# A change to a kernel

A Trainium2 kernel in raw Bass. Each change is traced through the code before it is run; then its result is given, and at the end why.

## The inputs

From the reference program:

~~~python
D_MODEL = 1024
BATCH = 1
SEQ = 1024
DEPTH = 1
DEC_BATCH = 8
DEC_SEQ = 4
PAST_LEN = 8192
PAGE_SIZE = 128
H_A = 4
DV_A = D_MODEL // H_A
DK_A = DV_A // 2
QK_A = H_A * DK_A
CONV_W = 4
H_B = 4
DV_B = D_MODEL // H_B
DK_B = DV_B // 2
QK_B = H_B * DK_B
GLA_RANK = 16
GLA_TAU = 16.0
CHUNK = 64
D_FF = ((8 * D_MODEL // 3 + 255) // 256) * 256
EPS = 1e-6
SPLIT_SIZES = (2 * QK_A, H_A * DV_A, H_A * DV_A, H_A, H_A,
               QK_B, QK_B, H_B * DV_B, H_B * DV_B, GLA_RANK,
               D_MODEL, D_MODEL)
N_IN = 2 * QK_A + 2 * H_A * DV_A + 2 * H_A + 2 * QK_B + 2 * H_B * DV_B + GLA_RANK + 2 * D_MODEL
kernel_name = "hybrid_mlstm_gla_adaln_step"
_drawn_inputs = setup_inputs
def setup_inputs(seed: int = 0) -> dict:
    key = jax.random.key(seed)
    ks = jax.random.split(key, 32)
    nrm = jax.random.normal
    D = D_MODEL
    inp = {}
    inp["x_prompt"] = nrm(ks[0], (BATCH, SEQ, D), jnp.float32)
    inp["x_sample"] = nrm(ks[1], (DEC_BATCH, DEC_SEQ, D), jnp.float32)
    inp["state_conv"] = nrm(ks[2], (DEPTH, DEC_BATCH, CONV_W - 1, 2 * QK_A), jnp.float32)
    inp["state_C"] = 0.1 * nrm(ks[3], (DEPTH, DEC_BATCH, H_A, DK_A, DV_A), jnp.float32)
    inp["state_n"] = nrm(ks[4], (DEPTH, DEC_BATCH, H_A, DK_A), jnp.float32)
    inp["state_m"] = 0.5 * nrm(ks[5], (DEPTH, DEC_BATCH, H_A), jnp.float32)
    inp["state_S"] = (DK_B ** -0.5) * nrm(ks[6], (DEPTH, DEC_BATCH, H_B, DK_B, DV_B), jnp.float32)
    inp["c_prompt"] = nrm(ks[7], (BATCH, D), jnp.float32)
    inp["c_sample"] = nrm(ks[8], (DEC_BATCH, D), jnp.float32)
    inp["g_norm1"] = 1.0 + 0.05 * nrm(ks[9], (DEPTH, D), jnp.float32)
    inp["g_norm2"] = 1.0 + 0.05 * nrm(ks[10], (DEPTH, D), jnp.float32)
    inp["w_ada"] = 0.5 * D ** -0.5 * nrm(ks[11], (DEPTH, D, 6 * D), jnp.float32)
    inp["b_ada"] = 0.02 * nrm(ks[12], (DEPTH, 6 * D), jnp.float32)
    inp["w_in"] = D ** -0.5 * nrm(ks[13], (DEPTH, D, N_IN), jnp.float32)
    inp["conv_w"] = 0.5 * nrm(ks[14], (DEPTH, CONV_W, 2 * QK_A), jnp.float32)
    inp["conv_b"] = 0.02 * nrm(ks[15], (DEPTH, 2 * QK_A), jnp.float32)
    inp["b_igate"] = 0.1 * nrm(ks[16], (DEPTH, H_A), jnp.float32)
    inp["b_fgate"] = jnp.linspace(3.0, 6.0, H_A, dtype=jnp.float32)[None, :] + 0.1 * nrm(ks[17], (DEPTH, H_A), jnp.float32)
    inp["g_head_a"] = 1.0 + 0.05 * nrm(ks[18], (DEPTH, H_A, DV_A), jnp.float32)
    inp["w_alpha"] = GLA_RANK ** -0.5 * nrm(ks[19], (DEPTH, GLA_RANK, QK_B), jnp.float32)
    inp["b_alpha"] = 2.0 + 0.1 * nrm(ks[20], (DEPTH, QK_B), jnp.float32)
    inp["g_head_b"] = 1.0 + 0.05 * nrm(ks[21], (DEPTH, H_B, DV_B), jnp.float32)
    inp["w_out"] = D ** -0.5 * nrm(ks[22], (DEPTH, D, D), jnp.float32)
    inp["w_ffn_gate"] = D ** -0.5 * nrm(ks[23], (DEPTH, D, D_FF), jnp.float32)
    inp["w_ffn_up"] = D ** -0.5 * nrm(ks[24], (DEPTH, D, D_FF), jnp.float32)
    inp["w_ffn_down"] = D_FF ** -0.5 * nrm(ks[25], (DEPTH, D_FF, D), jnp.float32)
    inp["g_final"] = 1.0 + 0.05 * nrm(ks[26], (D,), jnp.float32)
    return inp
def setup_inputs(seed=0):
    import zlib
    import numpy as np
    out = dict(_drawn_inputs(seed))
    spreads = {}
    factors = {'g_head_a': 7.318, 'g_head_b': 5.242, 'g_norm2': 3.851}
    for name, (base, spread) in spreads.items():
        noise = np.random.default_rng([zlib.crc32(name.encode()), seed]).standard_normal(out[name].shape)
        drawn = base * np.exp(spread * noise) if base else spread * noise
        out[name] = __import__('jax').numpy.asarray(drawn.astype(out[name].dtype))
    for name, factor in factors.items():
        out[name] = (out[name] * factor).astype(out[name].dtype)
    return out
~~~

## The kernel

This version passes the check below. Parts that the changes do not touch are left out, as marked.

~~~python
from contextlib import ExitStack
import concourse.bass as bass
from concourse import mybir
F32 = mybir.dt.float32
F32R = mybir.dt.float32r
BF16 = mybir.dt.bfloat16
U8 = mybir.dt.uint8
ALU = mybir.AluOpType
ACT = mybir.ActivationFunctionType
P = 128
D = 1024
KC = D // P
SEQ = 1024
NSEQ, SLEN = 8, 4
NS = NSEQ * SLEN
T = SEQ + NS
NC = SEQ // P
NT = NC + 1
# ... lines 19 to 57 left out
LEVELS = [64, 32, 16, 8, 4, 2, 1]
NL = len(LEVELS) + 1
# ... lines 60 to 82 left out
def mid(ap, n):
    return ap.unsqueeze(1).to_broadcast([ap.shape[0], n, ap.shape[1]])
def setup_phase(nc, g, a):
    with ExitStack() as ctx:
        sb = lambda n, s, d=F32: ctx.enter_context(nc.sbuf_tensor(n, s, d))
        sem = lambda n: ctx.enter_context(nc.semaphore(n))
# ... lines 89 to 99 left out
        ssq = sb("ssq", [P, NT])
# ... lines 101 to 113 left out
        NB = 4
        bank = lambda u: g.ps[u % NB]
        SMALLB, ADAB = g.ps[4], g.ps[5]
        O_V, O_C, O_N, O_S = 0, P, P + KC * NCOND, P + KC * NCOND + NSEQ * H
        def cols(q):
            return (q * 4 * P, 4 * P) if q < 2 else (SEQ, NS)
        with nc.Block() as block:
# ... lines 121 to 145 left out
            def _(pool):
# ... lines 147 to 168 left out
                for l, hs in enumerate(LEVELS):
                    n = P // (2 * hs)
                    v = lmf[:, l, :].rearrange("s (n w) -> s n w", w=2 * hs)[:, :, hs:2 * hs]
                    st.link(pool.memset(v, 1.0))
                    keep(v, 0, [[-2 * hs, n], [0, hs]], 1)
                    keep(v, hs - 1, [[2 * hs, n], [0, hs]], -1)
                st.link(pool.tensor_copy(lmf[:, NL - 1, :], g.ident[:, :]))
                st.link(pool.tensor_copy(g.lmask[:, :, :], lmf[:, :, :]))
                st.link(pool.memset(g.reset[:, :], 1.0))
                st.link(pool.memset(g.reset[:, 0:SEQ].rearrange("p (c t) -> p c t", t=P)[:, :, 0:1], 0.0))
                st.link(pool.memset(g.reset[:, SEQ:T].rearrange("p (b t) -> p b t", t=SLEN)[:, :, 0:1], 0.0))
                pool.memset(g.nout[:, :], 0.0).then_inc(s_const, 1)
                for u, (k, q) in enumerate(units):
                    c0, n = cols(q)
# ... lines 183 to 186 left out
            def _(pe):
# ... lines 188 to 196 left out
                for k in range(KC):
                    if O_S + (k + 1) * m > 512:
                        raise ValueError("the small transposes outgrow their bank")
# ... lines 200 to 211 left out
                for u, (k, q) in enumerate(units):
                    if u >= NB:
                        pe.wait_ge(s_ht, u - NB + 1)
                    for t in range(4 * q, min(4 * q + 4, NT)):
                        n = P if t < NC else NS
                        last = pe.transpose(bank(u)[:, (t - 4 * q) * P:(t - 4 * q) * P + n], xs[0:n, t, k * P:(k + 1) * P],
# ... lines 218 to 220 left out
            def _(act):
                act.wait_ge(s_x, 32)
                act.wait_ge(s_t, 1)
                for t in range(NT):
# ... lines 225 to 227 left out
                    act.activation(junk[0:n, :], xs[0:n, t, :], ACT.Square, accum_out=ssq[0:n, t:t + 1]).then_inc(s_ssq, 1)
                act.wait_ge(s_t, 2)
                act.activation(rstd[:, :], ssq[:, :], ACT.Sqrt).then_inc(s_sqrt, 1)
                for u, (k, q) in enumerate(units):
                    c0, n = cols(q)
# ... lines 233 to 235 left out
            def _(dve):
                st = Steps(dve, s_dve)
                dve.memset(ssq[:, :], 1.0).then_inc(s_t, 1)
# ... lines 239 to 246 left out
                dve.tensor_scalar(ssq[:, :], ssq[:, :], 1.0 / D, EPS, ALU.mult, ALU.add).then_inc(s_t, 1)
                dve.wait_ge(s_sqrt, 1)
                st.link(dve.reciprocal(ssq[:, :], rstd[:, :]))
                for t in range(NT):
                    n = P if t < NC else NS
                    dve.tensor_scalar(xs[0:n, t, :], xs[0:n, t, :], ssq[0:n, t:t + 1], None, ALU.mult).then_inc(s_xn, 1)
                dve.wait_ge(s_adau, KC)
                st.link(dve.tensor_tensor(g.ada[:, 0:2 * KC, :], ADAB[:, 0:2 * KC * NCOND].rearrange("p (n c) -> p n c", c=NCOND),
                                          bc(g.vec[:, 0:2 * KC].unsqueeze(2), NCOND), ALU.add))
                st.link(dve.scalar_tensor_tensor(am[:, :, :], g.ada[:, KC:2 * KC, :], 1.0,
                                                 bc(g.vec[:, V_G1:V_G1 + KC].unsqueeze(2), NCOND), ALU.add, ALU.mult))
                for u, (k, q) in enumerate(units):
# ... lines 259 to 261 left out
                    if q < 2:
                        dve.tensor_scalar(tmp[:, u % NTMP, :], bank(u)[:, :], am[:, k, 0:1], g.ada[:, k, 0:1],
                                          ALU.mult, ALU.add).then_inc(s_ht, 1)
                    else:
                        v = tmp[:, u % NTMP, 0:NS].rearrange("p (b r) -> p b r", r=SLEN)
                        st.link(dve.tensor_tensor(v, bank(u)[:, 0:NS].rearrange("p (b r) -> p b r", r=SLEN),
                                                  bc(am[:, k, 1:NCOND].unsqueeze(2), SLEN), ALU.mult))
                        dve.tensor_tensor(v, v, bc(g.ada[:, k, 1:NCOND].unsqueeze(2), SLEN), ALU.add).then_inc(s_ht, 1)
# ... lines 270 to 278 left out
AT_SLOT = {
    "S": [("rows", 6), ("conv_q", 14), ("silu_q", 17), ("vt0", 19), ("rows_t", 21), ("conv_k", 24), ("silu_k", 28), ("vt1", 29)],
    "A": [("select", 0), ("decay", 1), ("scores", 4), ("interq", 6), ("keys", 8), ("masked", 9), ("vt0", 14), ("vt1", 26)]
    + [(s, 11 + 2 * n) for n, s in enumerate(CHAIN)] + [("sample_out", 28)] + [(s, 29 + n) for n, s in enumerate(SAMPLE)]
    + [("gate0", 37), ("norm", 39), ("turn0", 44), ("gate1", 47), ("turn1", 47)],
    "B": [("alpha", 0), ("sums", 2)] + [(f"level{l}", 4 + 3 * l) for l in range(NL)] + [("keys", 27), ("masked", 28)]
    + [("conv_q", 6), ("silu_q", 10), ("vt0", 14), ("conv_k", 18), ("silu_k", 22), ("vt1", 26), ("gate_r0", 30), ("gate_r1", 42)]
    + [(s, 29 + n) for n, s in enumerate(CHAIN)] + [("sample_out", 37)] + [(s, 38 + n // 3) for n, s in enumerate(SAMPLE)]
    + [("gate0", 37), ("norm", 42), ("turn0", 46), ("gate1", 47), ("turn1", 47)],
}
for _w in "AB":
    AT_SLOT[_w] += [(f"ada_load{q}", 12 * q) for q in range(4)] + [(f"ada{q}", 12 * q + 9) for q in range(4)]
AT_SLOT["L"] = sorted([(s, {"gate_r0": 6, "gate0": 12, "gate_r1": 18, "gate1": 23, "norm": 23, "turn0": 23, "turn1": 23}.get(s, n // 2))
                       for s, n in AT_SLOT["B"] if s not in ("conv_q", "conv_k", "silu_q", "silu_k", "vt0", "vt1")],
# ... lines 293 to 299 stand in the diff
        out.append(("piece", s // 6, s // 3 % 2, s % 3))
        out += [(n,) for n, at in stages if at == s]
    assert len([x for x in out if len(x) == 1]) == len(stages)
    return out
TIMELINE = {w: timeline(w) for w in TILES}
USE = {w: {} for w in TILES}
NUSE = {}
for _w in TILES:
    _n = 0
    for _x in TIMELINE[_w]:
        if len(_x) == 1 and _x[0] in USES:
            USE[_w][_x[0]] = _n
            _n += USES[_x[0]]
    NUSE[_w] = _n
BEGUN = 1
NRB = 4
# ... lines 316 to 341 left out
def mixer_phase(nc, g, a, loops=True):
    with ExitStack() as ctx:
        sb = lambda n, s, d=F32: ctx.enter_context(nc.sbuf_tensor(n, s, d))
        sem = lambda n: ctx.enter_context(nc.semaphore(n))
# ... lines 346 to 350 left out
        K = [sb("k_a", [P, T]), sb("k_b", [P, T])]
# ... lines 352 to 355 left out
        G = sb("gate", [P, 2, T])
        TG = sb("gate_t", [P, T])
        AT = sb("scores_t", [P, T])
        QD = sb("q_decayed", [P, T])
        KD = sb("k_decayed", [P, NT * P])
        TA = sb("temp_a", [P, T])
        TB = sb("temp_b", [P, T])
# ... lines 363 to 368 left out
        cols = sb("gate_cols", [P, NT, 3 * H])
# ... lines 370 to 377 left out
        me = sb("m_ends", [H, 4, 2 * NC])
        ssq = sb("head_ssq", [P, NT])
        den = sb("head_den", [P, NT])
        ms = sb("head_ms", [P, NT])
# ... lines 382 to 403 left out
        s_d, s_E, s_qe, s_ke, s_at0 = sem("level_diff"), sem("level_exp"), sem("level_q"), sem("level_k"), sem("scores_zeroed")
# ... lines 405 to 439 left out
        def wait_use(e, w, i, n):
            e.wait_ge(s_full, uses_before(w, i, n)[0] + 1)
        def apart(e):
            e.nop(nofuse=True)
        def wait_read_use(e, w, i, n):
            e.wait_ge(s_free[n % NRB], uses_before(w, i, n)[1] + 1)
        def wait_read(e, w, i, stage):
            wait_read_use(e, w, i, USE[w][stage] + USES[stage] - 1)
        RB = lambda n: g.ps[4 + n % NRB]
        free = lambda n: s_free[n % NRB]
# ... lines 450 to 455 stand in the diff
            body("S", 0)
            if loops:
                with engine.Fori(0, H - 1) as i:
                    body("A", i)
                    body("B", i)
            else:
                for i in range(H - 1):
                    body("A", i)
                    body("B", i)
            body("A", H - 1)
            body("L", H - 1)
        with nc.Block() as block:
            @block.sync
            def _(sp):
# ... lines 470 to 493 left out
                def window(w, i):
                    for x in TIMELINE[w]:
# ... lines 496 to 500 left out
                        elif x[0].startswith("ada_load"):
# ... lines 502 to 505 left out
                            if q == 0:
                                sp.wait_ge(s_sts, BEGUN + two(w, i, 32))
                                apart(sp)
# ... lines 509 to 517 left out
                        elif x[0] == "rows_t":
                            sp.wait_ge(s_rows, 1)
                            sp.dma_start(a["m_p"][0].rearrange("o h -> h o"), me[:, 1, NC - 1:NC], allow_slow_non_contiguous=True).then_inc(s_small, 16)
                            sp.dma_start(a["m_s"][0].rearrange("b h -> h b"), me[:, 1, NC:2 * NC], allow_slow_non_contiguous=True).then_inc(s_small, 16)
# ... lines 522 to 529 left out
            def _(pe):
# ... lines 531 to 546 left out
                def window(w, i):
                    hd = 1 if isB(w) else 0
                    vw = DV if isB(w) else VX
                    q, k, v = Q[hd], K[hd], V[hd]
                    def use(n):
                        wait(pe, free(n), uses_before(w, i, n)[1])
                        return RB(n)
                    def full(ins):
                        ins.then_inc(s_full, 1)
                    def scores(n, kk, qq, samples=True):
                        for b in range(2):
                            bank = use(n + b)
                            for c in range(4 * b, 4 * b + 4):
                                last = pe.matmul(bank[:, (c % 4) * P:(c % 4 + 1) * P], kk[:, c * P:(c + 1) * P],
                                                 qq[:, c * P:(c + 1) * P], start=True, stop=True)
                            full(last)
                        if samples:
                            bank = use(n + 2)
                            apart(pe)
                            full(pe.matmul(bank[0:NS, 0:NS], kk[:, SEQ:T], qq[:, SEQ:T], start=True, stop=True))
                    def turned(n, src):
                        for b in range(2):
                            bank = use(n + b)
                            for c in range(4 * b, 4 * b + 4):
                                last = pe.transpose(bank[:, (c % 4) * P:(c % 4 + 1) * P], src[:, c * P:(c + 1) * P], g.ident[:, :])
                            full(last)
                        full(pe.transpose(use(n + 2)[0:NS, 0:P], src[:, SEQ:T], g.ident[:, :]))
                    for x in TIMELINE[w]:
# ... lines 575 to 579 left out
                        if name == "rows_t":
                            pe.wait_ge(s_rows, 1)
                            for b in range(2):
                                bank = use(n + b)
                                for c in range(4 * b, 4 * b + 4):
                                    last = pe.transpose(bank[:, (c % 4) * P:(c % 4) * P + 68], G[0:68, 0, c * P:(c + 1) * P],
                                                        g.ident[0:68, 0:68])
                                full(last)
                            full(pe.transpose(use(n + 2)[0:NS, 0:68], G[0:68, 0, SEQ:T], g.ident[0:68, 0:68]))
# ... lines 589 to 591 left out
                        elif name == "decay":
                            pe.wait_ge(s_sel, i + 1)
                            for b, (c0, m) in enumerate(PARTS):
                                last = pe.matmul(use(n + b)[:, 0:m], g.ones[0:H, :], TB[0:H, c0:c0 + m], start=True, stop=True)
                                if b < 2:
                                    full(last)
                            full(pe.matmul(RB(n + 2)[:, NS:NS + 2 * NC], g.ones[0:H, :], wcs[:, :], start=True, stop=True))
                        elif name == "scores":
                            pe.wait_ge(s_silu, i * 2 + 2)
                            scores(n, k, q)
                        elif name == "interq":
                            for b, (c0, m) in enumerate(PARTS):
                                full(pe.matmul(use(n + b)[:, 0:m], g.ones[32:32 + H, :], TB[32:32 + H, c0:c0 + m], start=True, stop=True))
                        elif name == "keys":
                            if isB(w):
                                pe.wait_ge(s_kt, i + 1)
                                turned(n, TB)
                            else:
                                turned(n, k)
                        elif name == "alpha":
                            pe.wait_ge(s_wah, i + 1)
                            for b, (c0, m) in enumerate(PARTS):
                                full(pe.matmul(use(n + b)[:, 0:m], walh[64:64 + RANK, :], rows[64:64 + RANK, c0:c0 + m], start=True, stop=True))
                        elif name.startswith("level"):
                            l = int(name[5:])
# ... lines 617 to 623 stand in the diff
                            c = CHAIN.index(name)
                            if c == 0:
                                wait_read(pe, w, i, "keys")
                                wait_read(pe, w, i, f"level{NL - 1}" if isB(w) else "scores")
                                if isB(w):
                                    pe.wait_ge(s_qd, i + 1)
                                else:
                                    wait_read(pe, w, i, "interq")
                            full(pe.matmul(use(n)[:, 0:vw], KD[:, c * P:(c + 1) * P], v[:, c, 0:vw], start=True, stop=True))
                            bank = use(n + 1)
                            last = pe.matmul(bank[:, 0:vw], AT[:, c * P:(c + 1) * P], v[:, c, 0:vw], start=True, stop=(c == 0))
                            if c:
                                wait_read_use(pe, w, i, USE[w][CHAIN[c - 1]])
                                last = pe.matmul(bank[:, 0:vw], QD[:, c * P:(c + 1) * P], SS[:, (c - 1) % 2, 0:vw], start=False, stop=True)
                            full(last)
                        elif name == "sample_out":
                            pe.wait_ge(s_km, two(w, i) + 1)
                            pe.wait_ge(s_stl, two(w, i, 16) + 16)
                            bank = use(n)
                            apart(pe)
                            pe.matmul(bank[0:NS, 0:vw], AT[0:NS, SEQ:T], v[0:NS, NC, 0:vw], start=True, stop=False)
                            for b in range(NSEQ):
                                last = pe.matmul(bank[0:NS, 0:vw], QM[:, b, :], ST[:, b, 0:vw], start=False, stop=(b == NSEQ - 1))
                            full(last)
                        elif name in SAMPLE:
                            b = SAMPLE.index(name)
                            full(pe.matmul(use(n)[:, 0:vw], TB[0:NS, b * P:(b + 1) * P], v[0:NS, NC, 0:vw], start=True, stop=True))
                        elif name in ("turn0", "turn1"):
                            j = int(name[4])
                            pe.wait_ge(s_hn, two(w, i) + 1)
                            for b in range(2):
                                bank = use(n + b)
                                for c in range(4 * b, 4 * b + 4):
                                    last = pe.transpose(bank[:, (c % 4) * P:(c % 4 + 1) * P], v[:, c, j * P:(j + 1) * P], g.ident[:, :])
                                full(last)
                            bank = use(n + 2)
                            apart(pe)
                            full(pe.transpose(bank[:, 0:NS], HS[0:NS, j * P:(j + 1) * P], g.ident[0:NS, 0:NS]))
                        elif name.startswith("ada") and name[3] != "_":
                            m = two(w, i, 4) + int(name[3])
                            pe.wait_ge(s_adl, m * 16 + 16)
                            bank = use(n)
                            for kc in range(KC):
                                last = pe.matmul(bank[:, 0:NCOND], wad[:, kc, :], g.cT[:, kc, :], start=(kc == 0), stop=(kc == KC - 1))
                            full(last)
                run(pe, None, window)
            @block.scalar
            def _(act):
# ... lines 672 to 676 left out
                def evacuate(w, i, l, c):
# ... lines 678 to 684 left out
                    cut = SEQ - c0 if last_c else n
# ... lines 686 to 698 left out
                    elif name in ("q", "k"):
                        last = act.activation((Q if name == "q" else K)[1][:, c0:c0 + n], src, ACT.Copy,
# ... lines 701 to 703 left out
                    elif name[0] == "o":
# ... lines 705 to 711 left out
                        last = act.activation(G[:, j, c0:c0 + n], src, ACT.Tanh, scale=0.5)
# ... lines 713 to 723 left out
                def window(w, i):
# ... lines 725 to 727 left out
                    for x in TIMELINE[w]:
# ... lines 729 to 738 left out
                        if name == "rows":
                            act.wait_ge(s_r1, 1)
                            act.activation(TB[0:H, :], TB[0:H, :], ACT.Exp).then_inc(s_r2, 1)
                            act.wait_ge(s_r2, 1)
                            act.activation(TB[0:H, :], TB[0:H, :], ACT.Ln, bias=1.0).then_inc(s_r2, 1)
                            act.wait_ge(s_r3, 1)
                            act.activation(rows[32:32 + H, :], TB[0:H, :], ACT.Exp)
                            act.activation(G[32:32 + H, 0, :], VS[0:H, :], ACT.Exp)
                            act.activation(wcr[:, :], me[:, 3, :], ACT.Exp)
                            act.activation(G[64:64 + H, 0, :], TA[0:H, :], ACT.Exp, scale=-1.0).then_inc(s_rows, 1)
# ... lines 749 to 752 left out
                        elif name in ("vt0", "vt1"):
                            j = int(name[2])
                            dst = V[0 if w in "SB" else 1]
                            for b in range(2):
                                wait_use(act, w, i, n + b)
                                act.activation(dst[:, 4 * b:4 * b + 4, j * P:(j + 1) * P],
                                               RB(n + b)[:, :].rearrange("p (c d) -> p c d", d=P), ACT.Copy).then_inc(free(n + b), 1)
                            wait_use(act, w, i, n + 2)
                            act.activation(dst[0:NS, NC, j * P:(j + 1) * P], RB(n + 2)[0:NS, 0:P], ACT.Copy).then_inc(free(n + 2), 1)
                        elif name == "decay":
                            act.wait_ge(s_warg, i + 1)
                            act.activation(TA[:, 0:SEQ], TA[:, 0:SEQ], ACT.Exp)
                            act.activation(TA[0:NS, SEQ:T], TA[0:NS, SEQ:T], ACT.Exp).then_inc(s_wexp, 1)
                        elif name == "alpha":
                            for b, (c0, m) in enumerate(PARTS):
                                wait_use(act, w, i, n + b)
                                last = act.activation(QD[:, c0:c0 + m], RB(n + b)[:, 0:m], ACT.Copy)
                                last.then_inc(free(n + b), 1)
                            act.wait_ge(s_nab, i + 1)
                            act.activation(TB[:, :], TB[:, :], ACT.Exp).then_inc(s_ln, 1)
                            act.wait_ge(s_ln, i * 2 + 1)
                            act.activation(TB[:, :], TB[:, :], ACT.Ln, bias=1.0).then_inc(s_ln, 1)
                        elif name == "sums":
                            level_exp(act, w, i, 0)
                        elif name.startswith("level"):
                            l = int(name[5:])
                            if l + 1 < NL - 1:
                                level_exp(act, w, i, l + 1)
                            elif l == NL - 1:
                                act.wait_ge(s_d, i * NL + NL)
                                act.activation(TB[:, :], TB[:, :], ACT.Exp, scale=1.0 / TAU)
                                act.activation(TA[:, :], TA[:, :], ACT.Exp, scale=1.0 / TAU).then_inc(s_E, 1)
                        elif name == "keys" and isB(w):
                            for b in range(2):
                                wait_use(act, w, i, n + b)
                                act.activation(KD[:, 512 * b:512 * b + 512], RB(n + b)[:, :], ACT.Copy).then_inc(free(n + b), 1)
                            wait_use(act, w, i, n + 2)
                            act.activation(KD[0:NS, SEQ:SEQ + P], RB(n + 2)[0:NS, 0:P], ACT.Copy).then_inc(free(n + 2), 1)
                        elif name in CHAIN or name == "sample_out":
# ... lines 792 to 796 left out
                            act.activation(dst, RB(u)[0:m, 0:vw], ACT.Copy).then_inc(s_hc, 1)
                            act.wait_ge(s_hc, two(w, i, NT) + (c + 1))
                            act.activation(RB(u)[0:m, 0:DV], RB(u)[0:m, 0:DV], ACT.Square,
                                           accum_out=ssq[0:m, c:c + 1]).then_inc(free(u), 1)
                        elif name == "norm":
                            act.wait_ge(s_ms, BEGUN + two(w, i) + 1)
                            act.activation(ms[:, :], ms[:, :], ACT.Sqrt).then_inc(s_sq, 1)
                def level_exp(act, w, i, l):
                    hs = LEVELS[l]
                    top = T if hs <= SLEN // 2 else SEQ
                    act.wait_ge(s_d, i * NL + (l + 1))
                    e = TB[:, 0:top].rearrange("p (n w) -> p n w", w=2 * hs)
                    act.activation(e[:, :, hs:2 * hs], e[:, :, hs:2 * hs], ACT.Exp, scale=1.0 / TAU)
                    act.activation(e[:, :, 0:hs], e[:, :, 0:hs], ACT.Exp, scale=-1.0 / TAU).then_inc(s_E, 1)
                run(act, None, window)
            @block.gpsimd
# ... lines 813 to 819 stand in the diff
                    _, s, _, before = half(w, i, l, h)
                    r = half(w, i, l, h)[0]
                    pool.wait_ge(s_hi, before + 1)
                    wait(pool, s_used, before - (SPL - 1))
                    pool.tensor_tensor(Wl[:, s], raw[:, r], Wh[:, s].bitcast(F32), ALU.subtract).then_inc(s_lo, 1)
                pool.nop().then_inc(s_sum, BEGUN)
                split_lo("S", 0, 0, 0)
                def window(w, i):
                    hd = 1 if isB(w) else 0
                    for x in TIMELINE[w]:
# ... lines 830 to 835 left out
                        name = x[0]
                        n = USE[w].get(name)
                        if name.startswith("level") and int(name[5:]) < NL - 1:
                            l = int(name[5:])
                            if l == 0:
                                wait_use(pool, w, i, USE[w]["alpha"])
                                apart(pool)
                                pool.memset(AT[:, :], 0.0).then_inc(s_at0, 1)
                            else:
# ... lines 845 to 851 stand in the diff
                                pool.wait_ge(s_qd, i + 1)
                            else:
                                wait_read(pool, w, i, "interq")
                            pool.tensor_tensor(QM[:, :, :], mid(QD[:, SEQ:T], NSEQ), g.seqrow[:, :, :], ALU.mult)
                            pool.tensor_tensor(TB[0:NS, 0:SEQ].rearrange("p (b d) -> p b d", b=NSEQ), mid(KD[0:NS, SEQ:SEQ + P], NSEQ),
                                               bc(g.seqcol[:, :].unsqueeze(2), P), ALU.mult).then_inc(s_km, 1)
                        elif name in ("turn0", "turn1") and isB(w):
                            j = int(name[4])
                            wait_read(pool, w, i, name)
                            pool.tensor_tensor(M[:, j, :], M[:, j, :], G[:, j, :], ALU.add).then_inc(s_sum, 1)
                run(pool, None, window)
            @block.vector
            def _(dve):
# ... lines 865 to 869 left out
                def conv(kt):
# ... lines 871 to 873 left out
                    dve.tensor_copy(g.pk[:, bass.ds(kt, 1), 0:W4 - 1].rearrange("p k j -> p (k j)"), Z[:, SEQ:ZP])
# ... lines 875 to 878 left out
                    for j in range(1, W4):
                        ins = dve.scalar_tensor_tensor(CV[:, 0:ZO], Z[:, j:j + ZO], col(V_CW + j * KC), CV[:, 0:ZO], ALU.mult, ALU.add)
# ... lines 881 to 883 left out
                def silu(m, dst, f):
                    dve.wait_ge(s_th, m)
                    link(dve.tensor_scalar(Z[:, 0:ZO], Z[:, 0:ZO], 1.0, 0.5 * f, ALU.add, ALU.mult))
                    dve.tensor_tensor(dst[:, 0:SEQ], Z[:, 0:SEQ], CV[:, 0:SEQ], ALU.mult)
                    tail = lambda v: v[:, ZP:ZN].rearrange("p (b t) -> p b t", t=ZS)[:, :, 0:SLEN]
                    dve.tensor_tensor(seqs(dst), tail(Z), tail(CV), ALU.mult).then_inc(s_silu, 1)
                def window(w, i):
                    hd = 1 if isB(w) else 0
                    vw = DV if isB(w) else VX
                    q, k, v = Q[hd], K[hd], V[hd]
                    if w == "A":
                        st.turn(i)
                    for x in TIMELINE[w]:
# ... lines 897 to 902 left out
                        elif name == "rows_t":
                            for b in range(2):
                                wait_use(dve, w, i, n + b)
                                src = RB(n + b)[:, :].rearrange("p (c r) -> p c r", r=P)
                                for r in range(3):
                                    ins = dve.tensor_copy(cols[:, 4 * b:4 * b + 4, r * H:(r + 1) * H], src[:, :, 32 * r:32 * r + H])
                                ins.then_inc(free(n + b), 1)
                            wait_use(dve, w, i, n + 2)
                            for r in range(3):
                                ins = dve.tensor_copy(cols[0:NS, NC, r * H:(r + 1) * H], RB(n + 2)[0:NS, 32 * r:32 * r + H])
                            ins.then_inc(free(n + 2), 1)
                            dve.wait_ge(free(n + 2), 1)
# ... lines 915 to 917 left out
                        elif name in ("silu_q", "silu_k"):
                            isk = name[-1] == "k"
                            m = (0 if w == "S" else i * 2 + 2) + (2 if isk else 1)
                            silu(m, (K if isk else Q)[0], 1.0 if isk else QSCALE)
                        elif name == "select":
                            one = g.ident[0:H, bass.ds(i, 1)]
                            dve.tensor_scalar(TB[0:H, :], rows[0:H, :], one, None, ALU.mult)
                            dve.tensor_scalar(TB[32:32 + H, :], rows[32:32 + H, :], g.ident[32:32 + H, bass.ds(i + 32, 1)], None, ALU.mult)
                            dve.tensor_copy(walh[64:64 + RANK, :], wal[64:64 + RANK, bass.ds(i * DK, DK)]).then_inc(s_wah, 1)
                            dve.tensor_scalar(wcs[:, :], wcr[:, :], one, None, ALU.mult).then_inc(s_sel, 1)
                            link(dve.tensor_copy(hcol[:, :, :], cols[:, :, :].rearrange("p c (q h) -> p c q h", h=H)[:, :, :, bass.ds(i, 1)]
                                                 .rearrange("p c q h -> p c (q h)")))
                        elif name == "decay":
                            for b in range(2):
                                wait_use(dve, w, i, n + b)
                                for c in range(4 * b, 4 * b + 4):
                                    ins = dve.scalar_tensor_tensor(TA[:, c * P:(c + 1) * P], RB(n + b)[:, (c % 4) * P:(c % 4 + 1) * P],
                                                                   hcol[:, c, 0:1], g.cmask[:, :], ALU.add, ALU.min)
                                ins.then_inc(free(n + b), 1)
                            wait_use(dve, w, i, n + 2)
                            dve.scalar_tensor_tensor(TA[0:NS, SEQ:T], RB(n + 2)[0:NS, 0:NS], hcol[0:NS, NC, 0:1], g.cmask_s[:, :],
                                                     ALU.add, ALU.min).then_inc(s_warg, 1)
                            dve.tensor_copy(sdec[:, :], RB(n + 2)[:, NS:NS + 2 * NC]).then_inc(free(n + 2), 1)
                        elif name == "scores":
                            dve.wait_ge(s_wexp, i + 1)
                            for b in range(2):
                                wait_use(dve, w, i, n + b)
                                dve.tensor_tensor(AT[:, 512 * b:512 * b + 512], RB(n + b)[:, :], TA[:, 512 * b:512 * b + 512],
                                                  ALU.mult).then_inc(free(n + b), 1)
                            wait_use(dve, w, i, n + 2)
                            dve.tensor_tensor(AT[0:NS, SEQ:T], RB(n + 2)[0:NS, 0:NS], TA[0:NS, SEQ:T], ALU.mult).then_inc(free(n + 2), 1)
                        elif name == "interq":
                            did(dve.memset(V[0][:, :, DV:VX], 1.0))
                            did(dve.tensor_copy(ST[:, :, DV:VX], g.n0T[:, :].rearrange("p (b h) -> p b h", h=H)[:, :, bass.ds(i, 1)]))
                            for b, (c0, m) in enumerate(PARTS):
                                wait_use(dve, w, i, n + b)
                                dve.tensor_tensor(QD[:, c0:c0 + m], RB(n + b)[:, 0:m], q[:, c0:c0 + m], ALU.mult).then_inc(free(n + b), 1)
                        elif name == "keys" and not isB(w):
                            for b in range(2):
                                wait_use(dve, w, i, n + b)
                                dve.tensor_tensor(KD[:, 512 * b:512 * b + 512].rearrange("p (c d) -> p c d", d=P),
                                                  RB(n + b)[:, :].rearrange("p (c d) -> p c d", d=P),
                                                  bc(hcol[:, 4 * b:4 * b + 4, 1:2], P), ALU.mult).then_inc(free(n + b), 1)
                            wait_use(dve, w, i, n + 2)
                            dve.tensor_scalar(KD[0:NS, SEQ:SEQ + P], RB(n + 2)[0:NS, 0:P], hcol[0:NS, NC, 1:2], None,
                                              ALU.mult).then_inc(free(n + 2), 1)
                        elif name == "alpha":
                            wait_read(dve, w, i, "alpha")
                            link(dve.tensor_scalar(QD[:, :], QD[:, :], g.vec[:, bass.ds(V_AL + i, 1)], None, ALU.add))
                            dve.scalar_tensor_tensor(TB[:, :], QD[:, :], -1.0, QD[:, :], ALU.mult, ALU.min).then_inc(s_nab, 1)
                        elif name == "sums":
                            dve.wait_ge(s_ln, i * 2 + 2)
                            link(dve.scalar_tensor_tensor(TB[:, :], QD[:, :], 0.0, TB[:, :], ALU.min, ALU.subtract))
                            link(dve.tensor_tensor_scan(TA[:, :], g.reset[:, :], TB[:, :], 0.0, ALU.mult, ALU.add))
                            level_diff(0, i)
                        elif name.startswith("level"):
                            l = int(name[5:])
# ... lines 975 to 981 stand in the diff
                                    level_diff(l + 1, i)
                                else:
                                    e, b = chunks(TB), chunks(TA)
                                    did(dve.tensor_tensor(e, bc(b[:, :, P - 1:P], P), b, ALU.subtract))
                                    e, b = seqs(TB), seqs(TA)
# ... lines 987 to 1002 stand in the diff
                                dve.tensor_tensor(TB[:, :], k[:, :], TB[:, :], ALU.mult).then_inc(s_kt, 1)
                                did(dve.tensor_copy(sdec[:, 0:NC], chunks(TA)[:, :, P - 1:P].rearrange("p c t -> p (c t)")))
                                did(dve.tensor_copy(sdec[:, NC:2 * NC], seqs(TA)[:, :, SLEN - 1:SLEN].rearrange("p c t -> p (c t)")))
                                dve.tensor_tensor(QD[:, :], q[:, :], TA[:, :], ALU.mult).then_inc(s_qd, 1)
                        elif name in CHAIN:
                            c = CHAIN.index(name)
                            wait_use(dve, w, i, n)
                            if c == 0:
                                ins = dve.tensor_copy(SS[:, 0, 0:vw], RB(n)[:, 0:vw])
                            else:
# ... lines 1013 to 1015 left out
                                ins = dve.scalar_tensor_tensor(SS[:, c % 2, 0:vw], SS[:, (c - 1) % 2, 0:vw], sdec[:, c:c + 1],
                                                               RB(n)[:, 0:vw], ALU.mult, ALU.add)
                            ins.then_inc(free(n), 1)
# ... lines 1019 to 1021 left out
                        elif name in SAMPLE:
# ... lines 1023 to 1026 left out
                            dve.scalar_tensor_tensor(ST[:, b, 0:vw], ST[:, b, 0:vw], sdec[:, NC + b:NC + b + 1], RB(n)[:, 0:vw],
                                                     ALU.mult, ALU.add).then_inc(free(n), 1)
# ... lines 1029 to 1031 left out
                        elif name == "norm":
                            wait_read(dve, w, i, "sample_out")
                            if not isB(w):
# ... lines 1035 to 1040 left out
                                link(dve.tensor_tensor(ms[:, :], ssq[:, :], den[:, :], ALU.mult))
                                link(dve.tensor_tensor(ms[:, :], ms[:, :], den[:, :], ALU.mult))
                                dve.tensor_scalar(ms[:, :], ms[:, :], 1.0 / DV, EPS, ALU.mult, ALU.add).then_inc(s_ms, 1)
                            else:
                                dve.tensor_scalar(ms[:, :], ssq[:, :], 1.0 / DV, EPS, ALU.mult, ALU.add).then_inc(s_ms, 1)
                            dve.wait_ge(s_sq, two(w, i) + 1)
                            link(dve.reciprocal(scl[:, :], ms[:, :]))
                            if not isB(w):
                                link(dve.tensor_tensor(scl[:, :], scl[:, :], den[:, :], ALU.mult))
                            dve.tensor_tensor(v[:, 0:NC, 0:DV], v[:, 0:NC, 0:DV], bc(scl[:, 0:NC].unsqueeze(2), DV), ALU.mult)
                            dve.tensor_scalar(HS[0:NS, 0:DV], HS[0:NS, 0:DV], scl[0:NS, NC:NT], None, ALU.mult).then_inc(s_hn, 1)
                        elif name in ("gate_r0", "gate_r1"):
                            j = int(name[-1])
                            wait_evacuated(dve, w, i, TILES[w].index(f"o{j}"))
                            dve.scalar_tensor_tensor(G[:, j, :], G[:, j, :], 1.0, TG[:, :], ALU.add, ALU.mult).then_inc(s_gr, 1)
                        elif name in ("gate0", "gate1"):
# ... lines 1057 to 1060 left out
                            if isB(w):
                                dve.wait_ge(s_gr, i * 2 + (j + 1))
                                ins = dve.tensor_tensor(G[:, j, :], G[:, j, :], TG[:, :], ALU.mult)
                            else:
                                ins = dve.scalar_tensor_tensor(G[:, j, :], G[:, j, :], 1.0, TG[:, :], ALU.add, ALU.mult)
                            ins.then_inc(s_gate, 1)
                        elif name in ("turn0", "turn1"):
# ... lines 1068 to 1071 left out
                            for b, (c0, m) in enumerate(PARTS):
                                wait_use(dve, w, i, n + b)
                                dst = G if isB(w) else M
                                dve.tensor_tensor(dst[:, j, c0:c0 + m], RB(n + b)[:, 0:m], G[:, j, c0:c0 + m], ALU.mult).then_inc(free(n + b), 1)
                        elif name.startswith("ada") and name[3] != "_":
                            m = two(w, i, 4) + (int(name[3]) + 2 * KC)
                            wait_use(dve, w, i, n)
                            dve.tensor_scalar(g.ada[:, bass.ds(m, 1), :].rearrange("p o c -> p (o c)"), RB(n)[:, 0:NCOND],
                                              g.vec[:, bass.ds(m, 1)], None, ALU.add).then_inc(free(n), 1)
                    if per and w == "B" and st.n != per:
                        raise ValueError(f"set dve_per to {st.n}")
                def level_diff(l, i):
                    hs = LEVELS[l]
                    top = T if hs <= SLEN // 2 else SEQ
                    b = TA[:, 0:top].rearrange("p (n w) -> p n w", w=2 * hs)
                    dve.tensor_tensor(TB[:, 0:top].rearrange("p (n w) -> p n w", w=2 * hs), b, bc(b[:, :, hs - 1:hs], 2 * hs),
                                      ALU.subtract).then_inc(s_d, 1)
                def rows_stage():
                    I, X, LF, B_, MM = M[0:H, 0, :], M[0:H, 1, :], AT[0:H, :], QD[0:H, :], TA[0:H, :]
# ... lines 1091 to 1095 left out
                    dve.scalar_tensor_tensor(TB[0:H, :], X, -1.0, X, ALU.mult, ALU.min).then_inc(s_r1, 1)
                    dve.wait_ge(s_r2, 2)
                    link(dve.scalar_tensor_tensor(LF, X, 0.0, TB[0:H, :], ALU.min, ALU.subtract))
                    did(dve.tensor_tensor_scan(B_, g.reset[0:H, :], LF, 0.0, ALU.mult, ALU.add))
                    did(dve.tensor_tensor_scan(MM[:, 0:SEQ], LF[:, 0:SEQ], I[:, 0:SEQ], 0.0, ALU.add, ALU.max))
                    for b in range(NSEQ):
                        r = slice(SEQ + b * SLEN, SEQ + (b + 1) * SLEN)
# ... lines 1103 to 1105 left out
                    for r, v in ((1, MM), (2, B_)):
                        for j, e in enumerate(ends(v)):
                            did(dve.tensor_copy(me[:, r, j * NC:(j + 1) * NC], e))
                    did(dve.tensor_copy(me[:, 0, NC:2 * NC], m0[:, :]))
                    dve.wait_ge(s_dve, st.value())
                    did(dve.tensor_copy(me[:, 0, 1:NC], me[:, 1, 0:NC - 1]))
                    did(dve.tensor_tensor(me[:, 3, :], me[:, 2, :], me[:, 1, :], ALU.subtract))
                    did(dve.tensor_tensor(rows[0:H, :], B_, MM, ALU.subtract))
                    did(dve.tensor_tensor(G[0:H, 0, :], I, B_, ALU.subtract))
                    dve.wait_ge(s_dve, st.value())
                    for f, col in ((chunks, slice(0, NC)), (seqs, slice(NC, 2 * NC))):
                        m = P if f is chunks else SLEN
                        did(dve.tensor_tensor(f(TB[0:H, :]), f(rows[0:H, :]), bc(me[:, 0, col].unsqueeze(2), m), ALU.add))
                        did(dve.tensor_tensor(f(VS[0:H, :]), f(G[0:H, 0, :]), bc(me[:, 3, col].unsqueeze(2), m), ALU.add))
                    dve.wait_ge(s_dve, st.value())
                    dve.tensor_tensor(me[:, 3, :], me[:, 3, :], me[:, 0, :], ALU.add).then_inc(s_r3, 1)
                run(dve, None, window)
NBLK = FT // 2
def ffn_phase(nc, g, a, loops=True):
    with ExitStack() as ctx:
        sb = lambda n, s, d=F32: ctx.enter_context(nc.sbuf_tensor(n, s, d))
        sem = lambda n: ctx.enter_context(nc.semaphore(n))
# ... lines 1128 to 1173 left out
        class Place:
            def __init__(self, j, steps_before, in_turn):
# ... lines 1176 to 1180 left out
                self.halves, self.pieces, self.fulls = n(HALVES), n(PIECES), n(SIGNAL)
# ... lines 1182 to 1188 left out
            def full(self, k):
                per, base = self.fulls
                return self.j * per + (base + k)
# ... lines 1192 to 1227 left out
        def wait_full(e, kind, pl, k):
            if kind == "down":
# ... lines 1230 to 1232 left out
                else:
                    e.wait_ge(s_piece, pl.full(11 * nh + r) + 1)
            else:
# ... lines 1236 to 1238 left out
                else:
                    e.wait_ge(s_piece, pl.full(2 * t + c) + 1)
# ... lines 1241 to 1243 left out
        with nc.Block() as block:
# ... lines 1245 to 1480 left out
            def _(dve):
                st = Steps(dve, s_dve)
                link = st.link
                def step(kind, b, par, pl):
# ... lines 1485 to 1489 left out
                    elif kind == "norm2":
# ... lines 1491 to 1505 left out
                        for k in range(KC):
# ... lines 1507 to 1516 left out
                            dve.tensor_tensor(v, v, bc(g.ada[:, 3 * KC + k, 1:NCOND].unsqueeze(2), SLEN), ALU.add).then_inc(s_h, 1)
# ... lines 1518 to 1548 left out
                def samples(kind, pl, k, n, vec, count):
# ... lines 1550 to 1555 left out
                    dve.tensor_tensor(X[:, n, SEQ:T], X[:, n, SEQ:T], stm[:, :], ALU.add).then_inc(s_stm, 1)
# ... lines 1557 to 1572 left out
                for t in range(NT):
# ... lines 1574 to 1581 left out
                    for b in range(2):
                        ins = dve.scalar_tensor_tensor(OT[0:n, t % 2, 512 * b:512 * b + 512], MISC[(2 * t + b) % 4][0:n, :], fss[0:n, t, 3:4],
# ... lines 1584 to 1587 left out
def build(nc, a, outs, loops=True):
# ... lines 1589 to 1592 left out
    with ExitStack() as ctx:
        sb = lambda n, s, d=F32: ctx.enter_context(nc.sbuf_tensor(n, s, d))
        g.ps = [ctx.enter_context(nc.psum_tensor(f"bank{n}", [P, 512], F32)) for n in range(8)]
# ... lines 1596 to 1601 left out
        g.lmask = sb("level_masks", [P, NL, P], U8)
# ... lines 1603 to 1640 left out
~~~

## The check

Each version is built for the chip and then run in the instruction-level simulator with its race detector on. The run must end, and the outputs must be finite and agree with the reference within bounds. A version can fail by a data race, a semaphore race, a deadlock, NaN or inf, wrong values, a read of memory that it has not written, or a refusal by the build. The simulator fills memory that was never written with NaN and refuses most reads of bytes that still belong to an earlier tile.

## Change 1, to the kernel above

~~~diff
--- before.py
+++ after.py
@@ -293,7 +293,7 @@
                       key=lambda x: x[1])
 USES = {"decay": 3, "scores": 3, "interq": 3, "keys": 3, "vt0": 3, "vt1": 3, "sample_out": 1, "turn0": 3, "turn1": 3,
         "alpha": 3, "rows_t": 3, **{s: 2 for s in CHAIN}, **{s: 1 for s in SAMPLE}, **{f"ada{q}": 1 for q in range(4)},
-        **{f"level{l}": (3 if l >= NL - 3 else 2) for l in range(NL)}}
+        **{f"level{l}": 1 + (l >= NL - 3) + (l == NL - 1) for l in range(NL)}}
 def timeline(w):
     out, stages = [], sorted(AT_SLOT[w], key=lambda x: x[1])
     for s in range(6 * len(TILES[w])):
@@ -450,6 +450,10 @@
         PARTS = [(0, 512), (512, 512), (SEQ, NS)]
         def chunks(v):
             return v[:, 0:SEQ].rearrange("p (c t) -> p c t", t=P)
+        HP = P // 2
+        def halves(v, l, right):
+            hs = LEVELS[l]
+            return v.rearrange("p (n w) -> p n w", w=2 * hs)[:, :, hs * right:hs * (1 + right)]
         def seqs(v):
             return v[:, SEQ:T].rearrange("p (b t) -> p b t", t=SLEN)
         def run(engine, turn, body):
@@ -617,7 +621,15 @@
                             if l < NL - 1:
                                 pe.wait_ge(s_qe, i * (NL - 1) + (l + 1))
                                 pe.wait_ge(s_ke, i * (NL - 1) + (l + 1))
-                                scores(n, KD, QD, samples=USES[name] == 3)
+                                bank = use(n)
+                                for c in range(NC):
+                                    last = pe.matmul(bank[:, c * HP:(c + 1) * HP], KD[:, c * P:(c + 1) * P],
+                                                     halves(QD[:, c * P:(c + 1) * P], l, 1), start=True, stop=True)
+                                full(last)
+                                if USES[name] == 2:
+                                    bank = use(n + 1)
+                                    apart(pe)
+                                    full(pe.matmul(bank[0:NS, 0:NS], KD[:, SEQ:T], QD[:, SEQ:T], start=True, stop=True))
                             else:
                                 scores(n, k, q)
                         elif name in CHAIN:
@@ -813,7 +825,7 @@
             def _(pool):
                 st = Steps(pool, s_pool)
                 pool.memset(raw[:, 0:2], 0.0).then_inc(s_zero, 1)
-                for buf, x in ((cols[:, :, :], 0.0), (G[:, 0, :], 0.0), (me[:, :, :], 0.0), (ssq[:, :], 1.0), (ms[:, :], 1.0)):
+                for buf, x in ((cols[:, :, :], 0.0), (G[:, 0, :], 0.0), (me[:, :, :], 0.0), (KD[:, SEQ:T], 0.0), (ssq[:, :], 1.0), (ms[:, :], 1.0)):
                     pool.memset(buf, x)
                 pool.memset(den[:, :], 1.0).then_inc(s_init, 1)
                 def split_lo(w, i, l, h):
@@ -845,7 +857,8 @@
                                 wait_use(pool, w, i, n - 1)
                             pool.wait_ge(s_E, i * NL + (l + 1))
                             top = T if LEVELS[l] <= SLEN // 2 else SEQ
-                            pool.tensor_tensor(KD[:, 0:top], K[1][:, 0:top], TB[:, 0:top], ALU.mult).then_inc(s_ke, 1)
+                            pool.tensor_tensor(halves(KD[:, 0:top], l, 0), halves(K[1][:, 0:top], l, 0), halves(TB[:, 0:top], l, 0),
+                                               ALU.mult).then_inc(s_ke, 1)
                         elif name == "masked":
                             wait_read(pool, w, i, "keys")
                             if isB(w):
@@ -975,7 +988,8 @@
                             if l < NL - 1:
                                 top = T if LEVELS[l] <= SLEN // 2 else SEQ
                                 dve.wait_ge(s_E, i * NL + (l + 1))
-                                dve.tensor_tensor(QD[:, 0:top], q[:, 0:top], TB[:, 0:top], ALU.mult).then_inc(s_qe, 1)
+                                dve.tensor_tensor(halves(QD[:, 0:top], l, 1), halves(q[:, 0:top], l, 1), halves(TB[:, 0:top], l, 1),
+                                                  ALU.mult).then_inc(s_qe, 1)
                                 dve.wait_ge(s_qe, i * (NL - 1) + (l + 1))
                                 dve.wait_ge(s_ke, i * (NL - 1) + (l + 1))
                                 if l < NL - 2:
@@ -987,16 +1001,25 @@
                                     dve.tensor_tensor(e, bc(b[:, :, SLEN - 1:SLEN], SLEN), b, ALU.subtract).then_inc(s_d, 1)
                             if l == 0:
                                 dve.wait_ge(s_at0, i + 1)
-                            c4 = lambda v: v.rearrange("p (c t) -> p c t", t=P)
-                            for b in range(2):
-                                wait_use(dve, w, i, n + b)
+                            if l < NL - 1:
+                                hs = LEVELS[l]
+                                right = halves(g.lmask[:, l, :], l, 1).unsqueeze(1).to_broadcast([P, NC, HP // hs, hs])
+                                wait_use(dve, w, i, n)
                                 apart(dve)
-                                dve.copy_predicated(c4(AT[:, 512 * b:512 * b + 512]), mid(g.lmask[:, l, :], 4),
-                                                    c4(RB(n + b)[:, :])).then_inc(free(n + b), 1)
-                            if USES[name] == 3:
-                                wait_use(dve, w, i, n + 2)
+                                dve.copy_predicated(AT[:, 0:SEQ].rearrange("p (c n w) -> p c n w", c=NC, w=2 * hs)[:, :, :, hs:2 * hs], right,
+                                                    RB(n)[:, :].rearrange("p (c n w) -> p c n w", c=NC, w=hs)).then_inc(free(n), 1)
+                            else:
+                                c4 = lambda v: v.rearrange("p (c t) -> p c t", t=P)
+                                for b in range(2):
+                                    wait_use(dve, w, i, n + b)
+                                    apart(dve)
+                                    dve.copy_predicated(c4(AT[:, 512 * b:512 * b + 512]), mid(g.lmask[:, l, :], 4),
+                                                        c4(RB(n + b)[:, :])).then_inc(free(n + b), 1)
+                            if l >= NL - 3:
+                                m = n + USES[name] - 1
+                                wait_use(dve, w, i, m)
                                 apart(dve)
-                                dve.copy_predicated(AT[0:NS, SEQ:T], g.lmask[0:NS, l, 0:NS], RB(n + 2)[0:NS, 0:NS]).then_inc(free(n + 2), 1)
+                                dve.copy_predicated(AT[0:NS, SEQ:T], g.lmask[0:NS, l, 0:NS], RB(m)[0:NS, 0:NS]).then_inc(free(m), 1)
                             wait_read(dve, w, i, name)
                             if l == NL - 1:
                                 dve.wait_ge(s_E, i * NL + NL)
~~~

### Trace

**Step 1. The hunks.**
1. `USES` for levels: 2,2,2,2,2,3,3,3 becomes 1,1,1,1,1,2,2,3. This moves all ring positions after the levels in B and L.
2. New `HP = 64` and a view helper `halves`.
3. PE level scores: eight matmuls of 64 columns into one ring bank, plus a sample matmul in `use(n + 1)` when two uses are declared.
4. Pool start: an added memset of `KD[:, SEQ:T]`.
5. Pool level: writes only left halves of `KD`.
6. DVE level: writes only right halves of `QD`.
7. DVE: one `copy_predicated` per level below 7 with a four-dimensional view, and the sample copy from use `m`.

**Step 2. The ring counts.** `LEVELS` has 7 entries, so `NL = 8`. PE at l=0..4 calls `use(n)` and `full` once. At l=5,6 `USES[name] == 2` holds, so `use(n + 1)` and a second `full` follow. At l=7 `scores(n, k, q)` keeps its default `samples=True`, giving three. DVE frees n at l<7, n and n+1 at l=7, and `m = n + USES[name] - 1` when l>=5: n+1, n+1, n+2. Takes and frees agree at every level.

Does a total that is not a multiple of 4 break `n % NRB`? Taking CHAIN and SAMPLE as 8 entries each, B held 66 uses before and holds 59 now; A holds 53. The old totals were not multiples of 4 either, and `NUSE` is summed from `USES`. The body of `uses_before` is left out; nothing printed fixes the old 66.

**Step 3. The packed bank.** `bank[:, c * HP:(c + 1) * HP]` for c=0 is columns 0:64, for c=3 192:256, for c=7 448:512. This is 512 fp32, exactly 2 KiB, and all 128 partitions are written. Does the repeated `start=True` destroy earlier columns? The Trainium skill (PSUM) states that the flag clears bits of the bank, not data, and each matmul here is a complete group. The data survives.

**Step 4. The moving operand.** `halves(QD[:, c * P:(c + 1) * P], l, 1)` is [128, 128/(2hs), hs]. At l=0 it is [128,1,64]; at l=3 (hs=8) [128,8,8]; at l=6 [128,64,1] with step 2. Each has 64 elements, matching 64 output columns, with the partition in dim 0. The output is a two-dimensional view, so a builder that compares ranks instead of counts would object; no printed line shows such a check. The stride is an ordinary element step and is a speed question.

**Step 5. Mapping of the copy.** Destination `AT[:, 0:SEQ]` viewed as [128, 8, 64/hs, 2hs], sliced to `hs:2 * hs`. Source viewed as [128, 8, 64/hs, hs], since 512/(8·hs) = 64/hs. For l=5 (hs=2): destination column c·128 + 4n + 2 + j; source column c·64 + 2n + j. The matmul's moving column 2n+j of chunk c is query c·128 + 4n + 2 + j. They agree. At l=0, n=0: destination c·128+64+j, source c·64+j. At l=6: destination c·128+2n+1, source c·64+n. All match.

The mask `halves(g.lmask[:, l, :], l, 1)` is [128, 64/hs, hs], broadcast over 8 chunks. `v` in the setup is the same right half, and `keep(v, 0, [[-2 * hs, n], [0, hs]], 1)` with its partner limits keys to the left half of the same block. The dropped columns are left-half queries, outside the columns where the level sets ones, so nothing needed is lost.

**Step 6. Legality of that copy.** Three free dimensions now appear instead of two. The Trainium skill's SBUF page describes operands as a start and step/count pairs in a 4-D layout, and its scalar-operand page names a DVE layout with three 3-D patterns. Three free dimensions fit either reading if the partition is counted apart. Destination dims c and n also merge, because 128 = (64/hs)·2hs. Only one data operand is in PSUM; the mask is U8 in SBUF as before. The read is fp32 from a bank start. No refusal follows from these lines.

**Step 7. Unwritten halves of KD.** The stationary operand still takes all of `KD[:, c * P:(c + 1) * P]`. Who wrote the right halves at l=0 in the first B? Body A precedes B, and its `keys` stage writes `KD[:, 512 * b:512 * b + 512]` for b=0,1, so all of 0:SEQ is finite. A stale key column affects only its own output partition, and the mask there is 0 for right-half keys.

For samples, A writes only `KD[0:NS, SEQ:SEQ + P]`, leaving partitions 32..127 unwritten. At l=5, `top = T`; pool fills columns 0,1 of every four; columns 2,3 would be unwritten on those partitions. The new memset of `KD[:, SEQ:T]` covers exactly them. At l=6 even columns are renewed and odd columns hold zeros or l=5 data. T/4 = 264 and T/2 = 528, so the views divide evenly.

**Step 8. Unwritten halves of QD.** Chunk matmuls read only right halves, written at the same level. The sample matmul reads all of `QD[:, SEQ:T]`; `alpha` writes every part in `PARTS`, including (1024, 32), so the left columns are finite and land in masked positions.

**Step 9. Order of the memset.** Pool issues it before `pool.memset(den[:, :], 1.0).then_inc(s_init, 1)`. The first printed KD writer is DVE in A, after DVE has written `cols` and `me` in S, which are memset in that same list. The waiter of `s_init` is in left-out lines; whether one precedes A's KD write cannot be read off directly. PE's reads at l=5 follow pool's later `s_ke` increment. GpSimd's core-skew warning concerns reading another core's partitions, and memset and multiply stay on their own, but that does not order the two; their order rests on the same `s_init` wait, carried back to Pool by its wait for `s_E`.

**Step 10. Overwrites while PE reads.** Pool at l>0 does `wait_use(pool, w, i, n - 1)`; n-1 is the last use before the level, so level l-1's matmuls, sample one included, are done. At l=0 it waits for `alpha`, behind A's chain on PE. DVE rewrites QD after `wait_read(dve, w, i, name)` of the previous level, whose last use is n or n+1, both later than PE's reads. TB is rewritten by `level_diff(l + 1, i)` only after both `s_qe` and `s_ke` waits, which remain.

**Step 11. AT and later readers.** Level 0 waits `s_at0`, so the zeros precede the first copy. Successive copies are ordered by `wait_read`, with the bank copy ahead of the sample copy on VectorE's FIFO queue. PE's chain waits for the read of `level7`, use n+2, last in DVE order. The number of linked DVE steps does not change, so the `dve_per` check keeps its count.

**Step 12. Deadlock.** PE at level l needs `s_qe` and `s_ke`; both come before DVE waits for the level's use. Pool waits for an earlier PE use only. Fewer uses per level loosen the ring of four.

**Step 13. Weighing.** No fault is found. The riskiest new access is the full-width stationary read of half-written KD; A's `keys` writes and the `KD[:, SEQ:T]` memset close it, with the mask discarding its rows. The remaining doubt is the builder's view of the three-dimensional moving operand and four-dimensional copy, and the hidden `s_init` wait. The forecast is a pass.

Verdict before the run: it passes the check (chance of passing: 82 in 100).

### Result

The version passed the check.

## Why change 1 passed

A near version read memory that it had not written, or went out of bounds:

~~~text
RuntimeError: Attempt to read data for sbuf tensor k_decayed (id: 51) accessed memory that's partially uninitialized
~~~

From that version to this one:

~~~diff
--- before.py
+++ after.py
@@ -826,5 +826,5 @@
                 st = Steps(pool, s_pool)
                 pool.memset(raw[:, 0:2], 0.0).then_inc(s_zero, 1)
-                for buf, x in ((cols[:, :, :], 0.0), (G[:, 0, :], 0.0), (me[:, :, :], 0.0), (ssq[:, :], 1.0), (ms[:, :], 1.0)):
+                for buf, x in ((cols[:, :, :], 0.0), (G[:, 0, :], 0.0), (me[:, :, :], 0.0), (KD[:, SEQ:T], 0.0), (ssq[:, :], 1.0), (ms[:, :], 1.0)):
                     pool.memset(buf, x)
                 pool.memset(den[:, :], 1.0).then_inc(s_init, 1)
~~~

The weak place is the sample corner of `KD`. At the levels below 7 Pool now writes only `halves(KD[:, 0:top], l, 0)`, yet at l=5 and l=6 PE still takes all of `KD[:, SEQ:T]` as the stationary operand.

At l=5 (hs=2) Pool fills columns 0 and 1 of every four. Body A's `keys` writes only `KD[0:NS, SEQ:SEQ + P]`, so on partitions 32 to 127 columns 2 and 3 have no other printed writer before the first level-5 read. The added `(KD[:, SEQ:T], 0.0)` supplies them.

The near version lacks only that entry, and its message names `k_decayed` as "partially uninitialized". The read is likely the level-5 sample matmul; the message names no instruction. The old kernel was protected by the full-width write `KD[:, 0:top]` with `top = T` at those levels.

The prompt columns need no memset: A's `keys` writes all of 0:SEQ on all partitions before the first B. A leftover right-half key column reaches only its own output partition, where the level mask is 0. The packed bank also agrees with the copy: source c·64 + n·hs + j goes to destination c·128 + n·2hs + hs + j.

The deciding rule, that every byte a matmul reads must have been written, comes from the check and the message. A chip run was not run.

The trace in hindsight. The forecast was right. Step 7 decided it: it found the unwritten columns 2 and 3 on partitions 32 to 127 and the memset that fills them.

Two steps contain false words. Step 7, "odd columns hold zeros or l=5 data": at l=6 column 3 of each four on partitions 0 to 31 holds A's `keys` values in the first B. Step 12, "Pool waits for an earlier PE use only": Pool also waits `s_E`, which ACT increments; no cycle follows. Step 7's "covers exactly them" is also too narrow: the memset writes all 32 sample columns on all 128 partitions, which includes the missing bytes.

The pass settles for the build and simulator the doubt about the three-dimensional moving operand and the copy with three free dimensions. Step 9 rested on left-out `s_init` waits, and step 2 on the left-out body of `uses_before`.

To carry over. When a full-width write is narrowed to part of a buffer that a matmul still reads whole, list who writes the remaining bytes, partition by partition, before the first read, even where a mask discards the result.
